# A change to a kernel

A Trainium2 kernel in raw Bass. Each change is traced through the code before it is run; then its result is given, and at the end why.

## The inputs

From the reference program:

~~~python
D_MODEL = 1024
BATCH = 1
SEQ = 512
DEPTH = 1
N_HEADS = 8
HEAD_DIM = 64
ATTN_WIDTH = N_HEADS * HEAD_DIM
KV_LATENT = 128
IDX_HEADS = 4
IDX_DIM = 32
TOPK_MAX = 256
Q_BLOCK = 128
ATTN_SCALE = HEAD_DIM ** -0.5
IDX_W_SCALE = (IDX_HEADS ** -0.5) * (IDX_DIM ** -0.5)
POOL_WINDOWS = (2, 4, 8, 16)
POOL_GROUPS = 4
POOL_GROUP_DIM = 128
POOL_WIDTH = POOL_GROUPS * POOL_GROUP_DIM
N_EXPERTS = 32
TOP_K = 4
D_FF = D_MODEL // 2
MOE_BLOCK = 512
SWIGLU_LIMIT = 7.0
SWIGLU_ALPHA = 1.702
RMS_EPS = 1e-6
COL_WIDTHS = (ATTN_WIDTH, KV_LATENT, IDX_HEADS * IDX_DIM, IDX_DIM, IDX_HEADS, POOL_WIDTH, D_MODEL, D_MODEL)
IN_WIDTH = sum(COL_WIDTHS)
SPLIT_OFFSETS = tuple(int(v) for v in np.cumsum(COL_WIDTHS)[:-1])
kernel_name = 'hybrid_dsa_pool_moe_adaln'
_drawn_inputs = setup_inputs
def setup_inputs(seed: int = 0) -> dict:
    key = jax.random.key(seed)
    ks = jax.random.split(key, 24)
    f32 = jnp.float32
    nrm = lambda k, shp, s: jax.random.normal(k, shp, f32) * s
    D = D_MODEL
    return {
        'x': nrm(ks[0], (BATCH, SEQ, D), 1.0),
        'c': nrm(ks[1], (BATCH, D), 1.0),
        'norm1_g': 1.0 + nrm(ks[2], (DEPTH, D), 0.05),
        'norm2_g': 1.0 + nrm(ks[3], (DEPTH, D), 0.05),
        'w_ada': nrm(ks[4], (DEPTH, D, 6 * D), 0.5 * D ** -0.5),
        'b_ada': nrm(ks[5], (DEPTH, 6 * D), 0.02),
        'w_in': nrm(ks[6], (DEPTH, D, IN_WIDTH), D ** -0.5),
        'kv_norm_g': 1.0 + nrm(ks[7], (DEPTH, KV_LATENT), 0.05),
        'w_uk': nrm(ks[8], (DEPTH, KV_LATENT, N_HEADS, HEAD_DIM), HEAD_DIM ** -0.5),
        'w_uv': nrm(ks[9], (DEPTH, KV_LATENT, N_HEADS, HEAD_DIM), KV_LATENT ** -0.5),
        'w_pool': nrm(ks[10], (DEPTH, POOL_GROUPS, POOL_GROUP_DIM, POOL_GROUP_DIM), POOL_GROUP_DIM ** -0.5),
        'pool_scale': 1.0 + nrm(ks[11], (DEPTH, POOL_WIDTH), 0.1),
        'w_a_up': nrm(ks[12], (DEPTH, ATTN_WIDTH, D), ATTN_WIDTH ** -0.5),
        'w_b_up': nrm(ks[13], (DEPTH, POOL_WIDTH, D), POOL_WIDTH ** -0.5),
        'w_out': nrm(ks[14], (DEPTH, D, D), D ** -0.5),
        'w_router': nrm(ks[15], (DEPTH, D, N_EXPERTS), D ** -0.5),
        'b_router': nrm(ks[16], (DEPTH, N_EXPERTS), 0.01),
        'w_gu': nrm(ks[17], (DEPTH, N_EXPERTS, D, 2 * D_FF), D ** -0.5),
        'b_gu': nrm(ks[18], (DEPTH, N_EXPERTS, 2 * D_FF), 0.02),
        'w_down': nrm(ks[19], (DEPTH, N_EXPERTS, D_FF, D), D_FF ** -0.5),
        'b_down': nrm(ks[20], (DEPTH, N_EXPERTS, D), 0.02),
        'final_g': 1.0 + nrm(ks[21], (D,), 0.05),
    }
def setup_inputs(seed=0):
    import zlib
    import numpy as np
    out = dict(_drawn_inputs(seed))
    spreads = {}
    factors = {'norm1_g': 2.991,
     'kv_norm_g': 4.879,
     'b_router': 11.006,
     'b_gu': 8.0,
     'b_down': 23.288,
     'norm2_g': 2.769}
    for name, (base, spread) in spreads.items():
        noise = np.random.default_rng([zlib.crc32(name.encode()), seed]).standard_normal(out[name].shape)
        drawn = base * np.exp(spread * noise) if base else spread * noise
        out[name] = __import__('jax').numpy.asarray(drawn.astype(out[name].dtype))
    for name, factor in factors.items():
        out[name] = (out[name] * factor).astype(out[name].dtype)
    return out
~~~

## The kernel

This version passes the check below. Parts that the changes do not touch are left out, as marked.

~~~python
import math
from contextlib import ExitStack
import concourse.bass as bass
from concourse import mybir
from concourse.alu_op_type import AluOpType as ALU
F32 = mybir.dt.float32
BF16 = mybir.dt.bfloat16
F32R = mybir.dt.float32r
U32 = mybir.dt.uint32
ACT = mybir.ActivationFunctionType
AX = mybir.AxisListType
P = 128
T, D = 512, 1024
C = T // P
KD = D // P
H, HD = 8, 64
# ... lines 17 to 23 left out
NE, TOPK, DFF = 32, 4, 512
KF = DFF // P
# ... lines 26 to 31 left out
COL_POOL = COL_TOK + TOKW
COL_GA = COL_POOL + PW
COL_GB = COL_GA + D
MASKED = -1e38
TAKEN = -3e38
HIDDEN = -1e30
NOWHERE = 4096.0
SLOTS = 96
NQ = 4
QW = D // NQ
# ... lines 42 to 49 stand in the diff
          slots=SLOTS):
    ctx = ExitStack()
    with ctx:
        def sb(name, shape, dt=F32):
            return ctx.enter_context(nc.sbuf_tensor(name, shape, dt))
        def sem(name):
            return ctx.enter_context(nc.semaphore(name))
        h2_dram = nc.dram_tensor("h2_rows", (T, D), F32).ap()
        y_dram = nc.dram_tensor("moe_rows", (T, D), F32).ap()
        ada_dram = nc.dram_tensor("ada_rows", (4, D), F32).ap()
# ... lines 60 to 62 left out
        small = sb("small", [P, 2048])
        apad = sb("apad", [P, PG, PAD + T])
        latent = sb("latent", [P, 2048])
        T3 = latent[:, 0:3 * T].rearrange("p (a t) -> p a t", a=3)
        ckv = latent[:, 3 * T:2048].rearrange("p (c l) -> p c l", c=C)
        wi = sb("wi", [P, C, IH])
        uvp = sb("uvp", [P, H, P])
        maskb = sb("maskb", [P, 1280])
# ... lines 71 to 101 left out
        sel3 = sb("sel3", [3 * NE, NE], BF16)
        WC = sb("WC", [P, NE])
        chosen = sb("chosen", [3 * NE, 2], BF16)
# ... lines 105 to 108 left out
        ps = ctx.enter_context(nc.psum_tensor("ps", [P, 8, CH], F32))
# ... lines 110 to 116 left out
        X = sb("X", [P, C, D])
# ... lines 118 to 128 left out
        h2 = [X[:, ch, :] for ch in range(C - 1)] + [apad_flat[:, PG * (PAD + T) - D:PG * (PAD + T)]]
# ... lines 130 to 142 left out
        ada_half = [small[0:97:32, 0:512], small[0:97:32, 1536:2048]]
# ... lines 144 to 147 left out
        uk = small[:, 0:512]
        ukT = area_b[:, 512:1024].rearrange("p (i t) -> p i t", i=4)
        wpool = small[:, 1536:2048].rearrange("p (g d) -> p g d", g=PG)
        relu = small[:, 512:1536].rearrange("p (i s) -> p i s", i=2)
        score = small[:, 0:512]
        bias_of = [maskb[:, 64 * ch * (ch + 1):64 * ch * (ch + 1) + P * (ch + 1)] for ch in range(C)]
# ... lines 154 to 166 left out
              for at in (2048, 4096)]
        b3 = maskb[0:3 * NE, 0:512].bitcast(BF16)
        braw = latent[0:3 * NE, 0:2 * T]
        bres = uvp[0:3 * NE, :, :].rearrange("p a t -> p (a t)")
        XG = apad_flat[:, 0:2 * SG * QW].rearrange("p (b g n) -> p b g n", b=2, g=SG)
        staged = [latent[:, 0:2 * T], n2b]
        xgT = [t.rearrange("p (k s) -> p k s", k=KD) for t in (mix[:, 0:KD * slots], natural[:, 0:KD * slots])]
        Y = mix[:, 1024:3072].rearrange("p (b d) -> p b d", b=2)
        up1, th, av = (t.rearrange("p (c q) -> p c q", c=3) for t in
# ... lines 176 to 182 stand in the diff
        combine = late[:, 0, :]
        place31 = late[0:slots, 1, 0:C]
        bdn = Y[P - NE:P, 1, :]
        fgb = late[:, 2:4, :].rearrange("p a t -> p (a t)")
        def ada_piece(j):
            return w_ada[0, :, j * CH:(j + 1) * CH].rearrange("(p k) n -> p k n", k=KD)
        def in_piece(at, width):
            return w_in[0, :, at:at + width].rearrange("(k p) n -> p k n", p=P)
        PIECES = ([("a", 0, ada_piece(0)), ("a", 2, ada_piece(2)), ("tok", 0, in_piece(COL_TOK, TOKW))]
                  + [("a", 1, ada_piece(1)), ("a", 3, ada_piece(3)), ("q", 0, in_piece(COL_Q, AW))]
                  + [("a", 4, ada_piece(4)), ("a", 5, ada_piece(5)), ("pool", 0, in_piece(COL_POOL, PW))]
                  + [("a", 6, ada_piece(6)), ("gb", 0, in_piece(COL_GB, CH)), ("a", 7, ada_piece(7))]
                  + [("a", 8, ada_piece(8)), ("a", 9, ada_piece(9)), ("gb", 1, in_piece(COL_GB + CH, CH))]
                  + [("a", 10, ada_piece(10)), ("a", 11, ada_piece(11))]
                  + [("wb", 0, w_b_up[0].rearrange("(k p) n -> p k n", p=P))]
                  + [("ga", i, in_piece(COL_GA + i * CH, CH)) for i in range(2)]
                  + [("wa", 0, w_a_up[0].rearrange("(k p) n -> p k n", p=P))]
                  + [("wo", i, w_out[0, :, i * CH:(i + 1) * CH].rearrange("(k p) n -> p k n", p=P))
                     for i in range(2)])
        slot_of = [0, 2, 0, 1, 3, 1] + [2, 0, 1] + [2, 0, 2] + [1, 2, 1] + [2, 2] + [0] + [2, 1] + [0] + [2, 1]
        before = [max((m for m in range(n) if slot_of[m] == slot_of[n]), default=None) for n in range(len(PIECES))]
# ... lines 204 to 214 left out
        JOBS = ([("sv", 0, "D")]
                + [("ada", 0, "A")] + [("xT", i, "A") for i in range(8)]
                + [("ada", 2, "A"), ("ada", 1, "A"), ("ada", 3, "A"), ("adac", 0, "D")]
                + [("tok", i, "D") for i in range(C)] + [("uk", 0, "A")] + [("tr", 0, "A"), ("tr", 1, "A")]
# ... lines 219 to 225 left out
        JOBS += [("L", i, "D") for i in range(4)] + [("gb", 0, "A"), ("ada", 7, "A")]
        for g in range(NGR):
# ... lines 228 to 230 left out
            if g < NGR - 1:
                JOBS += [("L", 4 * g + 4 + i, "D") for i in range(4)]
# ... lines 233 to 239 left out
            if g == 1:
                JOBS += [("row", 0, "D")]
            if g < 3:
                JOBS += [("ada", 8 + g, "A")]
        JOBS += [("B", m, "D") for m in range(KD)]
        JOBS += [("row", 1, "D")]
        JOBS += [("ga", 0, "A")]
        for m in range(KD):
            if m < KD - 1:
                JOBS += [("ga", m + 1, "A")]
            JOBS += [("A", m, "D")]
        JOBS += [("out", 2 * ch, "D") for ch in range(C)]
        JOBS += [("out", 2 * ch + 1, "D") for ch in range(C)]
        JOBS += [("h2T", i, "A") for i in range(6)]
        JOBS += [("rout", 0, "A"), ("rout", 1, "A"), ("rout", 2, "A"), ("h2T", 6, "A"), ("h2T", 7, "A"), ("rout", 3, "A"), ("rt", 0, "D"), ("rank", 0, "D"),
                 ("ix", 0, "D"), ("ix", 1, "D")]
        number = {(k, i): n for n, (k, i, _) in enumerate(JOBS)}
        emptied = [sum(1 for j in JOBS[:n + 1] if j[2] == JOBS[n][2]) for n in range(len(JOBS))]
        def bank(kind, i=0):
            return ps[:, (number[kind, i] - len(JOBS)) % 8, :]
# ... lines 260 to 269 left out
        job_done = sem("job_done")
        by_act, by_vec = sem("by_act"), sem("by_vec")
# ... lines 272 to 275 left out
        h2_out, y_begun = [sem("h2_out0"), sem("h2_out1")], [sem(f"y_begun{i}") for i in range(C)]
# ... lines 277 to 284 left out
        select_ok = sem("select_ok")
        max_ok, exp_ok, prob_ok = sem("max_ok"), sem("exp_ok"), sem("prob_ok")
        ss3_ok, h2_ok = sem("ss3_ok"), sem("h2_ok")
        nm_ok, ex_ok, wt_ok = sem("nm_ok"), sem("ex_ok"), sem("wt_ok")
        tok_ok, facts_ok, val_ok, rep_ok = sem("tok_ok"), sem("facts_ok"), sem("val_ok"), sem("rep_ok")
        staged_ok = sem("staged_ok")
        pool_steps, dve_steps = sem("pool_steps"), sem("dve_steps")
        up_ok, prod_ok = sem("up_ok"), sem("prod_ok")
        mask_ok, oh_ok, oh_used, idx_ok = sem("mask_ok"), sem("oh_ok"), sem("oh_used"), sem("idx_ok")
# ... lines 294 to 301 stand in the diff
        first_x_ok, xg_ok = sem("first_x_ok"), sem("xg_ok")
        actT_ok, y_ok = sem("actT_ok"), sem("y_ok")
        y_added = sem("y_added")
        narrow_done, y_left_ok, ov_nd = sem("narrow_done"), sem("y_left_ok"), sem("ov_nd")
        res_of = [sem(f"res{i}_of") for i in range(1, C)]
        bent_ok, res0_ok = sem("bent_ok"), sem("res0_ok")
        ov_go, ov_w, ov_oh, ov_ix, ov_idx, ov_xg = (sem("ov_" + n) for n in
                                                    ("go", "w", "oh", "ix", "idx", "xg"))
        ov_ch, ov_xt, ov_gu, ov_gt, ov_th, ov_av = (sem("ov_" + n) for n in
                                                    ("ch", "xt", "gu", "gt", "th", "av"))
        ov_at, ov_dn, ov_y, ov_add = (sem("ov_" + n) for n in ("at", "dn", "y", "add"))
        ov_rk, ov_i1, ov_up, ov_val, ov_rep = (sem("ov_" + n) for n in ("rk", "i1", "up", "val", "rep"))
        OVER = (T - 1) // slots
        moe_done, bd_ok, bd_in, fg_in = sem("moe_done"), sem("bd_ok"), sem("bd_in"), sem("fg_in")
        wtT_done, wtT_ok, yb_done = sem("wtT_done"), sem("wtT_ok"), sem("yb_done")
        place_ok, onehot_ok = sem("place_ok"), sem("onehot_ok")
        x2_ok, ss4_ok, res_ok, out_done = sem("x2_ok"), sem("ss4_ok"), sem("res_ok"), sem("out_done")
        def rows(dram):
            return dram.rearrange("(c p) d -> p c d", p=P)
        def spread(row, n=D):
# ... lines 322 to 349 stand in the diff
        BLOCKS = [(kind, m) for kind, count in (("q", 4), ("pool", PG), ("gb", KD), ("ga", KD)) for m in range(count)]
        block_no = {kb: n for n, kb in enumerate(BLOCKS)}
        turns = [(j[0], j[1]) for j in JOBS if (j[0], j[1]) in block_no or j[0] in ("B", "A")]
        turns += [("merged", k) for k in range(KD)]
        turn_no = {kb: n for n, kb in enumerate(turns)}
        wb_flat = wb_hl[:, :, :, :, :].rearrange("p b a k n -> p b a (k n)")
        def merged_part(k, a):
            return wb_flat[:, buffer_of(("merged", k)), a, 0:T]
        def w_out_part(k, a):
            return wb_flat[:, buffer_of(("merged", k)), a, T:T + CH]
        def buffer_of(kb):
            return turn_no[kb] % 2
        def buffer_free(eng, kb):
            if turn_no[kb] >= 2:
# ... lines 364 to 366 left out
                else:
                    eng.wait_ge(job_done, number[kind, m] + 1)
# ... lines 369 to 377 left out
        def _(sp):
            sp.dma_start(cnd[:, 0, :], c[0, :].rearrange("(p k) -> p k", k=KD)).then_inc(c_in, 16)
            sp.dma_start(X[:, :, :], rows(x[0])).then_inc(x_in, 16)
            sp.dma_start(sv[0:16, :], b_ada[0, 0:2 * D].rearrange("(r n) -> r n", n=P)).then_inc(sv_in, 16)
            sp.dma_start(sv[16:24, :], norm1_g[0].rearrange("(r n) -> r n", n=P)).then_inc(sv_in, 16)
            sp.dma_start(sv[24:28, :], pool_scale[0].rearrange("(r n) -> r n", n=P)).then_inc(sv_in, 16)
            def used(n):
                kind, i, _ = PIECES[n]
                if kind == "a":
                    sp.wait_ge(job_done, number["ada", i] + 1)
# ... lines 388 to 391 left out
                else:
                    sp.wait_ge(job_done, number[LAST_JOB[kind, i]] + 1)
            for n, (kind, i, src) in enumerate(PIECES):
                if before[n] is not None:
                    used(before[n])
                sp.dma_start(piece(kind, i), src).then_inc(piece_in[slot_of[n]], 16)
                if n == 4:
                    sp.dma_start(kvgb[:, :], spread(kv_norm_g[0], LAT)).then_inc(kvg_in, 16)
                if n == 5:
                    sp.dma_start(wr[:, :, :], w_router[0].rearrange("(p k) n -> p k n", k=KD)).then_inc(wr_in, 16)
                    sp.wait_ge(consts, 1)
                    sp.dma_start(br[0:NE, :], b_router[0].rearrange("(e o) -> e o", o=1)).then_inc(wr_in, 16)
# ... lines 404 to 468 stand in the diff
            for ch in range(C):
                if ch:
                    sp.wait_ge(res_of[ch - 1], 1)
                else:
                    sp.wait_ge(res_ok, 1)
                sp.dma_start(rows(out[0])[:, ch, :], res[:, ch, :]).then_inc(out_done, 16)
            sp.wait_ge(out_done, 16 * C)
        @block.gpsimd
        def _(pool):
# ... lines 478 to 512 left out
            link(nc.gpsimd.memset(sel3[:, :], 0.0))
            for part in range(3):
                link(nc.gpsimd.affine_select(out=sel3[:, :], in_=sel3[:, :], compare_op=ALU.not_equal, fill=1.0,
# ... lines 516 to 541 left out
            for g, w in enumerate(WINDOWS):
                block_low(block_no["pool", g] + 2)
                pool.wait_ge(by_act, emptied[number["pool", g]])
                if g == 0:
                    pool.wait_ge(job_done, number["qlat", H - 1] + 1)
# ... lines 547 to 558 left out
            pool.wait_ge(job_done, number["z", PG - 1] + 1)
            for half in range(2):
                pool.dma_start(ada_half[half],
                               b_ada[0, 2 * D:6 * D].rearrange("(r a n) -> r a n", r=4, a=2)[:, half, :]
# ... lines 563 to 565 left out
            pool.wait_ge(job_done, number["V", C - 1] + 1)
# ... lines 567 to 581 left out
            pool.wait_ge(by_vec, emptied[number["row", 1]])
# ... lines 583 to 590 left out
            pool.wait_ge(job_done, number["A", KD - 1] + 1)
            nc.gpsimd.memset(XG[:, :, :, :], 0.0).then_inc(xg_clear, 1)
            pool.wait_ge(xg_clear, 1)
            def begin_y(ch):
                pool.wait_ge(by_vec, emptied[number["out", 2 * ch + 1]])
                pool.dma_start(rows(y_dram)[:, ch, :], X[:, ch, :]).then_inc(y_begun[ch], 16)
            begin_y(0)
            for ch in range(C):
# ... lines 599 to 601 left out
                if ch >= 2:
                    pool.wait_ge(h2_out[ch % 2], 16)
                nc.gpsimd.tensor_copy(staged[ch % 2].rearrange("p (a k f) -> p k a f", a=NQ, k=KD),
                                      h2[ch].rearrange("p (k a f) -> p k a f", a=NQ, k=KD)).then_inc(staged_ok, 1)
                pool.wait_ge(staged_ok, ch + 1)
                pool.dma_start(rows(h2_dram)[:, ch, :], staged[ch % 2]).then_inc(h2_out[ch % 2], 16)
# ... lines 608 to 612 left out
            def gather(b, which, done):
                for g in range(SG):
                    pool.indirect_dma_start(out=XG[:, b, g, :], out_offset=None, in_=h2_quarters,
                                            in_offset=bass.IndirectOffsetOnAxis(ap=which(g), axis=0),
                                            bounds_check=last_quarter, oob_is_err=False).then_inc(done, 16)
            def scatter(b, which, done):
                pool.indirect_dma_start(out=y_dram, in_=Y[0:slots, b, :], in_offset=None,
                                        out_offset=bass.IndirectOffsetOnAxis(ap=which, axis=0),
                                        bounds_check=last_row, oob_is_err=False,
                                        compute_op=ALU.add).then_inc(done, 16)
# ... lines 623 to 633 left out
            for s_ in h2_out:
# ... lines 635 to 663 left out
            nc.gpsimd.tensor_tensor(attn[:, 0:D], Yin[:, 0, :], fgb, ALU.mult).then_inc(bent_ok, 1)
            pool.wait_ge(bent_ok, 1)
            pool.wait_ge(res0_ok, 1)
            nc.gpsimd.tensor_scalar(res[:, 0, :], attn[:, 0:D], rstd4[:, 0:1], None, ALU.mult).then_inc(res_ok, 1)
        @block.scalar
        def _(act):
# ... lines 670 to 674 left out
            def job(kind, i=0):
                act.wait_ge(job_done, number[kind, i] + 1)
# ... lines 677 to 681 left out
            for ch in range(C):
                link(nc.scalar.activation(xn[:, ch, :], X[:, ch, :], ACT.Square, accum_out=ss[:, ch:ch + 1]))
            nc.scalar.activation(ss, ss, ACT.Sqrt, scale=1.0 / D, bias=eps).then_inc(ss_ok, 1)
            act.wait_ge(rstd_ok, 1)
            for ch in range(C):
                nc.scalar.activation(xn[:, ch, :], X[:, ch, :], ACT.Copy,
# ... lines 688 to 712 left out
            act.wait_ge(job_done, number["ada", 3] + 1)
# ... lines 714 to 770 left out
            for g in range(NGR):
# ... lines 772 to 777 left out
                if g == NGR - 1:
                    act.wait_ge(job_done, number["L", 4 * NGR - 1] + 1)
# ... lines 780 to 806 left out
            act.wait_ge(job_done, number["B", KD - 1] + 1)
# ... lines 808 to 810 left out
            for m in range(KD):
                src = job("ga", m)
                if m >= 2:
                    act.wait_ge(by_vec, emptied[number["A", m - 2]])
# ... lines 815 to 817 left out
            for k in range(KD):
                front_came(act, "wo", 0)
                act.wait_ge(by_vec, emptied[number["A", k]])
# ... lines 821 to 832 left out
            for ch in range(C):
                act.wait_ge(by_vec, emptied[number["out", 2 * ch + 1]])
                link(nc.scalar.activation(sq, X[:, ch, :], ACT.Square, accum_out=ss3[:, ch:ch + 1]))
                nc.scalar.activation(ss3[:, ch:ch + 1], ss3[:, ch:ch + 1], ACT.Sqrt, scale=1.0 / D,
                                     bias=eps).then_inc(ss3_ok, 1)
            for ch in range(C - 1):
                h2T_copy(ch)
            for ch in range(C - 1):
                logits(ch)
            h2T_copy(C - 1)
            logits(C - 1)
            act.wait_ge(nm_ok, 1)
# ... lines 845 to 851 stand in the diff
            for e in range(NE - 1):
                if e:
                    act.wait_ge(av_ok, e)
                gate_sigmoid(e)
            act.wait_ge(wtT_done, 1)
            nc.scalar.activation(combine[P - NE:P, :], ps[P - NE:P, 7, :], ACT.Copy).then_inc(wtT_ok, 1)
            act.wait_ge(av_ok, NE - 1)
            gate_sigmoid(NE - 1)
            most = act.value_load(cmaxi[0:1, 0:1], min_val=0, max_val=T)
            with act.If(most > slots):
                with act.Fori(0, OVER) as r:
                    with act.Fori(0, NE) as e:
                        n = r * NE + e
                        act.wait_ge(ov_ix, n + 1)
                        nc.scalar.activation(chosen[:, 0:1], sel3[:, bass.ds(e, 1)], ACT.Copy).then_inc(ov_ch, 1)
                        act.wait_ge(ov_gu, n + 1)
# ... lines 868 to 870 left out
            for ch in range(C):
                act.wait_ge(x2_ok, ch + 1)
                link(nc.scalar.activation(res[:, ch, :], Yin[:, ch, :], ACT.Square, accum_out=ss4[:, ch:ch + 1]))
                nc.scalar.activation(ss4[:, ch:ch + 1], ss4[:, ch:ch + 1], ACT.Sqrt, scale=1.0 / D,
                                     bias=eps).then_inc(ss4_ok, 1)
        @block.vector
        def _(dve):
# ... lines 878 to 882 left out
            def job(kind, i=0):
                dve.wait_ge(job_done, number[kind, i] + 1)
# ... lines 885 to 894 left out
            v.tensor_copy(svT[:, :], job("sv")[:, 0:28]).then_inc(by_vec, 1)
            def modulation(half, done):
# ... lines 897 to 900 left out
                v.scalar_tensor_tensor(out=A1[:, at], in0=A1[:, at], scalar=1.0, in1=svT[:, 16 + 4 * half:20 + 4 * half],
                                       op0=ALU.add, op1=ALU.mult).then_inc(done, 1)
# ... lines 903 to 911 left out
            dve.wait_ge(by_vec, emptied[number["sv", 0]])
# ... lines 913 to 915 left out
            dve.wait_ge(by_act, emptied[number["xT", 7]])
# ... lines 917 to 919 left out
            modulation(1, by_vec)
            dve.wait_ge(by_vec, emptied[number["adac", 0]])
# ... lines 922 to 924 left out
            for ch in range(C):
                b_ = job("tok", ch)
                dve.wait_ge(ss2_ok, ch + 1)
                if ch >= 2:
                    dve.wait_ge(job_done, number["tr", ch - 2] + 1)
# ... lines 930 to 935 left out
                v.tensor_scalar(wi[:, ch, :], b_[:, 2 * P + IDIM:2 * P + IDIM + IH], IDX_SCALE, None,
                                ALU.mult).then_inc(by_vec, 1)
            dve.wait_ge(by_vec, emptied[number["tok", C - 1]])
            relus = [0]
            def select(ch, apart=False):
                n = P * (ch + 1)
                s = score[:, 0:n]
                for h in range(IH):
                    dve.wait_ge(by_act, emptied[number["idx", 4 * ch + h]])
# ... lines 945 to 971 left out
            def ada_rows(n):
                b_ = job("row", n)
                for j in range(4 * n + 4, 4 * n + 8):
                    r, half = (j - 4) // 2, (j - 4) % 2
                    row = small[32 * r:32 * r + 1, 1536 * half:1536 * half + CH]
                    last = v.tensor_tensor(row, b_[32 * (j % 4):32 * (j % 4) + 1, :], row, ALU.add)
                last.then_inc(by_vec, 1)
            last_scores = relu[:, 1, :]
            TAKES = (3, 3, 3, 3)
            def maxima(g):
                ch = g // 2
                n = P * (ch + 1)
                for i in range(4):
                    s = 4 * g + i
                    if g:
                        dve.wait_ge(job_done, number["PT", s - 4] + 1)
                    v.tensor_tensor_reduce(out=Lt[:, i, 0:n], in0=job("L", s)[:, 0:n], in1=bias_of[ch], scale=1.0,
                                           scalar=-3.0e38, op0=ALU.add, op1=ALU.max,
                                           accum_out=am[:, 0, s:s + 1]).then_inc(by_vec, 1)
                    dve.wait_ge(by_vec, emptied[number["L", s]])
# ... lines 992 to 1030 left out
            for m in range(KD):
                b_ = job("B", m)
                dve.wait_ge(by_act, emptied[number["gb", m]])
                v.scalar_tensor_tensor(out=mT[:, m, :], in0=mT[:, m, :], scalar=1.0, in1=b_, op0=ALU.add,
                                       op1=ALU.mult).then_inc(by_vec, 1)
# ... lines 1036 to 1047 left out
            for m in range(KD):
# ... lines 1049 to 1055 left out
                dve.wait_ge(by_act, emptied[number["ga", m]])
                t = relu[:, m % 2, :]
                link(v.scalar_tensor_tensor(out=t, in0=t, scalar=1.0, in1=b_, op0=ALU.add, op1=ALU.mult))
                v.tensor_tensor(mT[:, m, :], mT[:, m, :], t, ALU.add).then_inc(by_vec, 1)
# ... lines 1060 to 1067 left out
            def h2_rows(ch):
                dve.wait_ge(ss3_ok, ch + 1)
                link(v.reciprocal(rstd3[:, ch:ch + 1], ss3[:, ch:ch + 1]))
                link(v.scalar_tensor_tensor(out=natural, in0=X[:, ch, :], scalar=rstd3[:, ch:ch + 1], in1=A2b,
# ... lines 1072 to 1078 left out
            def x1_half(ch, half):
                b_ = job("out", 2 * ch + half)
                sl = slice(half * CH, (half + 1) * CH)
# ... lines 1082 to 1084 left out
                v.tensor_tensor(X[:, ch, sl], X[:, ch, sl], t, ALU.add).then_inc(by_vec, 1)
# ... lines 1086 to 1093 left out
            dve.wait_ge(by_vec, emptied[number["out", 2 * C - 1]])
            h2_rows(C - 1)
            v.tensor_copy(lg[:, :, 0:NE], job("rt")[:, 0:C * NE].rearrange("p (c e) -> p c e", c=C)).then_inc(by_vec, 1)
            dve.wait_ge(by_vec, emptied[number["rt", 0]])
# ... lines 1098 to 1108 left out
            def token_softmax():
                dve.wait_ge(ex_ok, C)
                link(v.tensor_tensor(wts[:, :, :], ex[:, :, :], mask[:, :, :], ALU.mult))
                link(v.reduce_sum(sm[:, 0, :], wts[:, :, :], axis=AX.X))
# ... lines 1113 to 1123 left out
            v.tensor_reduce(cmax[:, :], b_[:, C * NE:(C + 1) * NE], op=ALU.max, axis=AX.X)
# ... lines 1125 to 1127 left out
            v.tensor_scalar(rankm[:, :, :], rankm[:, :, :], -1.0, None, ALU.add).then_inc(by_vec, 1)
            dve.wait_ge(by_vec, emptied[number["rank", 0]])
            def activate(up_done, th_done, gate, prod, done, n):
                dve.wait_ge(*up_done)
                dve.wait_ge(*th_done)
                v.tensor_scalar(up1, ups, LIMIT + 1.0, 1.0 - LIMIT, ALU.min, ALU.max).then_inc(gate, 1)
                dve.wait_ge(gate, n)
                v.scalar_tensor_tensor(out=up1, in0=th, scalar=SIG_MAX, in1=up1, op0=ALU.min,
                                       op1=ALU.mult).then_inc(prod, 1)
                dve.wait_ge(prod, n)
                v.scalar_tensor_tensor(out=av, in0=gates, scalar=LIMIT, in1=up1, op0=ALU.min,
                                       op1=ALU.mult).then_inc(done, 1)
            def token_rows(b_, lo, n):
# ... lines 1141 to 1146 left out
                return v.reduce_sum(WC[0:slots, lo:lo + n], b_[0:slots, :, 3:6], axis=AX.X)
# ... lines 1148 to 1163 left out
            dve.wait_ge(h2_out[1], 8 * C)
# ... lines 1165 to 1169 left out
            def weigh_narrow(b, w, at=3):
                for j in range(4):
                    sl = slice(j * 2 * P, (j + 1) * 2 * P)
                    v.scalar_tensor_tensor(out=Y[SA:slots, b, sl], in0=ps[SB * j:SB * (j + 1), at + 1, 0:2 * P],
                                           scalar=WC[SA:slots, w:w + 1], in1=g2b[SA:slots, sl],
                                           op0=ALU.mult, op1=ALU.mult)
            def weigh_wide(b, w, done, at=3):
                for g in range(2):
                    sl = slice(g * CH, (g + 1) * CH)
                    v.scalar_tensor_tensor(out=Y[0:SA, b, sl], in0=ps[SA * g:SA * (g + 1), at, :], scalar=WC[0:SA, w:w + 1],
                                           in1=g2b[0:SA, sl], op0=ALU.mult, op1=ALU.mult).then_inc(done[g], 1)
            def weighted(e, b, reused=True, at=3):
                dve.wait_ge(narrow_done, e + 1)
# ... lines 1183 to 1208 stand in the diff
                    one_hot(g)
                if e + 1 < NE:
                    rows(e + 1)
                if e == 2:
                    dve.wait_ge(oh_used, NE // OHE)
                    token_rows(bank("ix", 1)[:, 6 * OHE:], 2 * OHE, NE - 2 * OHE).then_inc(val_ok, 1)
                if e == 3:
                    dve.wait_ge(rep_ok, 2)
                    quarter_rows(2 * OHE, NE - 2 * OHE)
                gated(e)
# ... lines 1219 to 1230 left out
            dve.wait_ge(job_done, number["rout", C - 1] + 1)
# ... lines 1232 to 1245 left out
            with dve.If(most > slots):
                with dve.Fori(0, OVER) as r:
# ... lines 1248 to 1250 left out
                    with dve.Fori(0, NE) as e:
                        n = r * NE + e
                        dve.wait_ge(ov_go, n + 1)
                        for ch in range(C):
                            last = v.tensor_scalar(oh[0][:, 0, ch, :], ranks[:, :], rankm[:, ch, bass.ds(e, 1)], None,
                                                   ALU.is_equal)
                        last = v.tensor_copy(ovf, facts[:, :, bass.ds(e, 1), :].rearrange("p c e a -> p c (e a)"))
# ... lines 1258 to 1261 left out
                        v.reduce_sum(WC[0:slots, 0:1], b_[0:slots, 3:6], axis=AX.X)
# ... lines 1263 to 1274 left out
                        activate((ov_gu, n + 1), (ov_th, n + 1), ov_up, ov_gt, ov_av, n + 1)
# ... lines 1276 to 1278 left out
                        dve.wait_ge(ov_dn, n + 1)
# ... lines 1280 to 1300 left out
        def _(pe):
            mm = nc.tensor.matmul
            def start(kind, i=0):
                n = number[kind, i]
                if n >= 8:
                    pe.wait_ge(by_act if JOBS[n - 8][2] == "A" else by_vec, emptied[n - 8])
# ... lines 1307 to 1313 left out
            def chain(out_, pairs, done=None, by=1, start_=True):
                for n, (a, b) in enumerate(pairs):
                    last = mm(out_, a, b, start=(n == 0 and start_), stop=(n == len(pairs) - 1))
                if done is not None:
                    last.then_inc(done, by)
                return last
            def emptied_by(kind, i=0):
                n = number[kind, i]
                pe.wait_ge(by_act if JOBS[n][2] == "A" else by_vec, emptied[n])
# ... lines 1323 to 1325 left out
            def ada_part(j):
# ... lines 1327 to 1329 left out
                for k in range(KD):
                    at = 32 * (k % 4)
                    last = mm(b_[at:at + 32, :], cnd[:, 2, k:k + 1].broadcast_to([P, 32]), w[:, k, :], start=(k < 4),
                              stop=(k >= 4), tile_position=(0, at))
# ... lines 1334 to 1386 left out
            def index_chunk(ch):
# ... lines 1388 to 1390 left out
                for h in range(IH):
                    b_ = start("idx", 4 * ch + h)
                    r = slice(IDIM * h, IDIM * (h + 1))
                    mm(b_[:, 0:P * (ch + 1)], qiT[r, ch * P:(ch + 1) * P], kiT[r, 0:P * (ch + 1)], start=True,
                       stop=True, tile_position=(IDIM * h, 0)).then_inc(job_done, 1)
# ... lines 1396 to 1411 left out
            for h in range(H):
# ... lines 1413 to 1415 left out
                mm(b_, ukT[r, h // 2, :], qT[r, h // 2, :], start=True, stop=True,
                   tile_position=(HD * (h % 2), 0)).then_inc(job_done, 1)
# ... lines 1418 to 1422 left out
            def ada_sums(n):
                b_ = start("row", n)
                for j in range(4 * n + 4, 4 * n + 8):
                    emptied_by("ada", j)
                    at = 32 * (j % 4)
                    last = mm(b_[at:at + 32, :], ones[:, 0:32], acc[j], start=True, stop=True, tile_position=(0, at))
# ... lines 1429 to 1442 left out
            for g in range(NGR):
# ... lines 1444 to 1465 left out
                if hh:
# ... lines 1467 to 1469 left out
                    for a in range(4):
                        for q in range(2):
                            at = HD * q
                            last = mm(b_[at:at + HD, a * P:(a + 1) * P], uvp[:, 2 * a + q, at:at + HD],
                                      o_latT[:, 2 * a + q, :], start=True, stop=True, tile_position=(0, at))
# ... lines 1475 to 1505 left out
            def router(ch):
# ... lines 1507 to 1510 left out
                for k in range(KD):
                    at = NE * (k % 4)
                    last = mm(b_[at:at + NE, 0:P], wr[:, k, :], h2T[:, k, ch * P:(ch + 1) * P], start=(k < 4),
                              stop=(k >= 4), tile_position=(0, at))
# ... lines 1515 to 1538 left out
            b_ = start("rt")
# ... lines 1540 to 1549 left out
                chain(b_[:, ch * NE:(ch + 1) * NE], [(onesb[:, :], maskh[:, k, :]) for k in range(ch)]
                      + [(tri[:, :], maskh[:, ch, :])])
            chain(b_[:, C * NE:(C + 1) * NE], [(onesb[:, :], maskh[:, k, :]) for k in range(C)], job_done)
            def up_all(b, bias, arrived, done, between={}):
                for g in range(SG):
                    for j in range(4):
                        mm(ps[SB * j:SB * (j + 1), g, 0:2 * P], bias.broadcast_to([3 * NE, SB]), b3_of[:, j, :, :],
                           start=True, stop=False, tile_position=(0, SB * j))
                for k in range(KD):
                    w = arrived(k)
# ... lines 1560 to 1567 stand in the diff
                return last
            def down_narrow(act, arrived, at=3):
                for k in range(KF):
# ... lines 1571 to 1577 stand in the diff
                for k in range(KF):
# ... lines 1579 to 1608 stand in the diff
                              start=True, stop=True, tile_position=(0, SB * a))
                return last
            def quarter_rows(lo, n):
                pe.wait_ge(val_ok, 1 if lo == 0 else 2)
                for g in range(SG):
                    last = quarter_copies(g, g * n, n, val[0:slots, lo:lo + n])
                last.then_inc(rep_ok, 1)
            def places(g):
                pe.wait_ge(oh_ok, g + 1)
                if g == 0:
# ... lines 1619 to 1638 left out
            def expert(e, groups=()):
                if e:
                    pe.wait_ge(xg_ok, e)
                    pe.wait_ge(av_ok, e)
# ... lines 1643 to 1660 left out
            for ch in range(C):
                last = mm(ps[P - NE:P, 7, ch * P:(ch + 1) * P], wts[:, ch, :], ident[:, :], start=True, stop=True,
                          tile_position=(0, P - NE))
# ... lines 1664 to 1670 left out
            with pe.If(most > slots):
                with pe.Fori(0, OVER) as r:
                    with pe.Fori(0, NE) as e:
                        n = r * NE + e
                        pe.wait_ge(ov_oh, n + 1)
                        for ch in range(C):
                            last = mm(ps[0:slots, 7, 0:6], oh[0][:, 0, ch, :], ovf[:, ch, :], start=(ch == 0), stop=(ch == C - 1))
                        last.then_inc(ov_ix, 1)
                        pe.wait_ge(ov_val, n + 1)
                        for g in range(SG):
                            last = quarter_copies(g, g, 1, val[0:slots, 0:1])
# ... lines 1682 to 1692 stand in the diff
            pe.wait_ge(onehot_ok, 1)
            pe.wait_ge(y_left_ok, NE)
            for ch in range(C):
                for half in range(2):
                    if half:
                        pe.wait_ge(y_ok, NE)
                    last = mm(ps[:, 2 * ch + half, :], combine[:, ch * P:(ch + 1) * P], Y[:, 1, half * CH:(half + 1) * CH],
                              start=True, stop=True)
                last.then_inc(yb_done, 1)
_INS = ['x', 'c', 'norm1_g', 'norm2_g', 'w_ada', 'b_ada', 'w_in', 'kv_norm_g', 'w_uk', 'w_uv', 'w_pool',
        'pool_scale', 'w_a_up', 'w_b_up', 'w_out', 'w_router', 'b_router', 'w_gu', 'b_gu', 'w_down', 'b_down',
        'final_g']
def kernel(**inputs):
# ... lines 1706 to 1715 left out
    args.append(nc.dram_tensor("out_0_dram", (1, T, D), F32, kind="ExternalOutput").ap())
# ... lines 1717 to 1719 left out
~~~

## The check

Each version is built for the chip and then run in the instruction-level simulator with its race detector on. The run must end, and the outputs must be finite and agree with the reference within bounds. A version can fail by a data race, a semaphore race, a deadlock, NaN or inf, wrong values, a read of memory that it has not written, or a refusal by the build. The simulator fills memory that was never written with NaN and refuses most reads of bytes that still belong to an earlier tile.

## Change 1, to the kernel above

~~~diff
--- before.py
+++ after.py
@@ -42,8 +42,8 @@
 SG = SLOTS // 32
 CH = 512
 SA, SB = 64, SLOTS - 64
-PER = 6
-PRE = 18
+PER = 3
+PRE = 8
 SIG_MAX = 1.0 / (1.0 + math.exp(-ALPHA * LIMIT))
 def trunk(nc, x, c, norm1_g, norm2_g, w_ada, b_ada, w_in, kv_norm_g, w_uk, w_uv, w_pool, pool_scale,
           w_a_up, w_b_up, w_out, w_router, b_router, w_gu, b_gu, w_down, b_down, final_g, out,
@@ -176,7 +176,7 @@
                        (mix[:, 3584:3584 + 3 * P], attn[:, 512:512 + 3 * P], attn[:, 1024:1024 + 3 * P]))
         actT = [attn[:, at:at + KF * slots].rearrange("p (k s) -> p k s", k=KF) for at in (0, 1536)]
         gates, ups = ps[:, 0:SG, 0:P], ps[:, 0:SG, P:2 * P]
-        b3_of = maskb[0:3 * NE, 0:512].bitcast(BF16).rearrange("p (n j f) -> p j n f", j=4, f=32)
+        b3_of = maskb[0:3 * NE, 0:512].bitcast(BF16).rearrange("p (n j f) -> p j n f", j=4, f=P)
         facts = maskb[:, 512:512 + C * NE * 3].bitcast(BF16).rearrange("p (c e a) -> p c e a", c=C, a=6)
         ovf = maskb[:, 1024:1024 + C * 3].bitcast(BF16).rearrange("p (c a) -> p c a", c=C)
         late = small[:, :].rearrange("p (a t) -> p a t", a=4)
@@ -294,8 +294,8 @@
         b3_ok = sem("b3_ok")
         act_chain, dve_chain, pool_chain = sem("act_chain"), sem("dve_chain"), sem("pool_chain")
         xg_in = [sem("xg_in0"), sem("xg_in1")]
-        half_in = [sem(f"half_in{i}") for i in range(PRE)]
-        half_used = sem("half_used")
+        block_in = [sem(f"block_in{i}") for i in range(PRE)]
+        blocks_used = sem("blocks_used")
         tx_done = sem("tx_done")
         first_ok = sem("first_ok")
         th_ok, av_ok = sem("th_ok"), sem("av_ok")
@@ -322,28 +322,21 @@
             return row.rearrange("(o n) -> o n", o=1).broadcast_to([P, n])
         def up_source(e, q):
             gu = w_gu[0, bass.ds(e, 1), :, :].rearrange("a (p k) n -> p (a k n)", k=KD)
-            return gu[:, q * PAIR:(q + 1) * PAIR]
-        def down_source(e, q):
-            dn = w_down[0, bass.ds(e, 1), :, :].rearrange("a (k p) n -> p (a k) n", k=KF)
-            return dn[:, 2 * q:2 * q + 2, :]
-        PAIR = 2 * D
+            return gu[:, q * BLOCK:(q + 1) * BLOCK]
+        def down_source(e):
+            return w_down[0, bass.ds(e, 1), :, :].rearrange("a (p k) n -> p (a k n)", k=KF)
+        BLOCK = 4 * D
         pairs = [area_b[:, :], area_a[:, :], ring[slot_of[NFP - 3]], hT[:, :, :].rearrange("p k t -> p (k t)"), ring3[:, :],
                  ring[slot_of[NFP - 2]], ring[slot_of[NFP - 1]]]
-        last_pair = X[:, :, :].rearrange("p c d -> p (c d)")
-        homes = ([t[:, i * PAIR:(i + 1) * PAIR] for t in pairs for i in range(2)] + [small[:, :], latent[:, :]]
-                 + [last_pair[:, i * PAIR:(i + 1) * PAIR] for i in range(2)])
-        kept = [i for i in range(PRE) if i != 2 * len(pairs)]
-        home_of = list(range(PRE)) + [kept[i % len(kept)] for i in range(NE * PER - PRE)]
+        homes = pairs + [X[:, :, :].rearrange("p c d -> p (c d)")]
         Yin = pairs[0].rearrange("p (c d) -> p c d", c=C)
         res = pairs[2].rearrange("p (c d) -> p c d", c=C)
-        def half_home(n):
-            return homes[home_of[n]]
-        def held_before(n):
-            return max(m for m in range(n) if home_of[m] == home_of[n])
+        def home(n):
+            return homes[n % PRE]
         def up_no(e, q):
-            return q if isinstance(e, int) and e == 0 else e * PER - 2 + q
-        def down_no(e, q):
-            return e * PER + (4 if isinstance(e, int) and e == NE - 1 else 8) + q
+            return q if e == 0 else e * PER - 1 + q
+        def down_no(e):
+            return e * PER + (2 if e == NE - 1 else 4)
         def front_came(eng, kind, i=0):
             n = place[kind, i]
             eng.wait_ge(piece_in[slot_of[n]], 16 * (slot_of[:n + 1].count(slot_of[n])))
@@ -404,65 +397,46 @@
             sp.wait_ge(job_done, number["ga", KD - 1] + 1)
             for ch in range(C):
                 sp.dma_start(X[:, ch, :], rows(x[0])[:, ch, :]).then_inc(rows_back[ch], 16)
-            def load_up(e, q, n):
-                sp.dma_start(half_home(n), up_source(e, q)).then_inc(half_in[home_of[n]], 16)
-            def load_down(e, q, n):
-                sp.dma_start(half_home(n).rearrange("p (k n) -> p k n", k=2), down_source(e, q)).then_inc(half_in[home_of[n]], 16)
-            load_up(0, 0, 0)
-            load_up(0, 1, 1)
-            load_up(0, 2, 2)
-            load_up(0, 3, 3)
+            def load_up(e, q):
+                n = up_no(e, q)
+                sp.dma_start(home(n), up_source(e, q)).then_inc(block_in[n % PRE], 16)
+            def load_down(e):
+                n = down_no(e)
+                sp.dma_start(home(n), down_source(e)).then_inc(block_in[n % PRE], 16)
+            load_up(0, 0)
+            load_up(0, 1)
             used(NFP - 3)
-            load_up(1, 0, 4)
-            load_up(1, 1, 5)
+            load_up(1, 0)
             sp.wait_ge(job_done, number["A", KD - 1] + 1)
-            load_up(1, 2, 6)
-            load_up(1, 3, 7)
+            load_up(1, 1)
             used(NFP - 2)
-            load_down(0, 0, 8)
-            load_down(0, 1, 9)
-            load_up(2, 0, 10)
-            load_up(2, 1, 11)
+            load_down(0)
+            load_up(2, 0)
             used(NFP - 1)
-            load_up(2, 2, 12)
-            load_up(2, 3, 13)
-            sp.wait_ge(by_vec, emptied[number["out", 2 * C - 1]])
-            load_down(1, 0, 14)
-            sp.wait_ge(job_done, number["rt", 0] + 1)
-            sp.wait_ge(h2_out[0], 8 * C)
-            load_down(1, 1, 15)
+            load_up(2, 1)
             sp.wait_ge(tx_done, 1)
             for s_ in y_begun:
                 sp.wait_ge(s_, 16)
-            load_up(3, 0, 16)
-            load_up(3, 1, 17)
-            def refill_up(e, q):
-                n = up_no(e, q)
-                sp.wait_ge(half_used, held_before(n) + 1)
-                load_up(e, q, n)
-            def refill_down(e, q):
-                n = down_no(e, q)
-                sp.wait_ge(half_used, held_before(n) + 1)
-                load_down(e, q, n)
+            load_down(1)
             for e in range(3, NE):
-                for q in range(2 if e == 3 else 0, 4):
-                    refill_up(e, q)
                 for q in range(2):
-                    refill_down(e - 1, q)
+                    sp.wait_ge(blocks_used, up_no(e, q) - PRE + 1)
+                    load_up(e, q)
+                sp.wait_ge(blocks_used, down_no(e - 1) - PRE + 1)
+                load_down(e - 1)
                 if e == 5:
                     sp.dma_start(bdn, b_down[0]).then_inc(bd_in, 16)
                     sp.dma_start(fgb, spread(final_g)).then_inc(fg_in, 16)
-            for q in range(2):
-                refill_down(NE - 1, q)
+            sp.wait_ge(blocks_used, down_no(NE - 1) - PRE + 1)
+            load_down(NE - 1)
             most = sp.value_load(cmaxi[0:1, 0:1], min_val=0, max_val=T)
             with sp.If(most > slots):
                 with sp.Fori(0, OVER) as r:
                     with sp.Fori(0, NE) as e:
                         sp.wait_ge(ov_go, r * NE + e + 1)
-                        for q in range(4):
-                            sp.dma_start(half_home(q), up_source(e, q)).then_inc(ov_w, 16)
                         for q in range(2):
-                            sp.dma_start(half_home(4 + q).rearrange("p (k n) -> p k n", k=2), down_source(e, q)).then_inc(ov_w, 16)
+                            sp.dma_start(home(q), up_source(e, q)).then_inc(ov_w, 16)
+                        sp.dma_start(home(2), down_source(e)).then_inc(ov_w, 16)
             sp.wait_ge(moe_done, 1)
             for ch in range(C):
                 sp.dma_start(Yin[:, ch, :], rows(y_dram)[:, ch, :]).then_inc(rows_back[ch], 16)
@@ -845,7 +819,7 @@
             for ch in range(C):
                 nc.scalar.activation(ex[:, ch, :], lg[:, ch, 0:NE], ACT.Exp, bias=nm1[:, ch:ch + 1]).then_inc(ex_ok, 1)
             def gate_sigmoid(e):
-                act.wait_ge(half_used, up_no(e, 3) + 1)
+                act.wait_ge(blocks_used, up_no(e, 1) + 1)
                 nc.scalar.activation(th, gates, ACT.Sigmoid, scale=ALPHA).then_inc(th_ok, 1)
             act.wait_ge(tx_done, 1)
             nc.scalar.activation(xgT[0], turned(4), ACT.Copy).then_inc(first_x_ok, 1)
@@ -1183,26 +1157,26 @@
                 if reused:
                     dve.wait_ge(y_added, e * 16 - 16)
                 weigh_narrow(b, e, at)
-                dve.wait_ge(half_used, down_no(e, 1) + 1)
+                dve.wait_ge(blocks_used, down_no(e) + 1)
                 weigh_wide(b, e, (y_left_ok, y_ok), at)
             def turn_act(b, done):
                 v.transpose(actT[b].rearrange("p k (g s) -> p g k s", g=SG),
-                            av.rearrange("p g (k f) -> p g k f", k=KF)).then_inc(done, 1)
+                            av.rearrange("p g (f k) -> p g k f", k=KF)).then_inc(done, 1)
             def turn_rows(b, done):
                 v.transpose(xgT[b].rearrange("p k (g s) -> p g k s", g=SG),
                             XG[:, b, :, :].rearrange("p g (k f) -> p g k f", k=KD)).then_inc(done, 1)
             def gated(e):
-                activate((half_used, up_no(e, 3) + 1), (th_ok, e + 1), up_ok, prod_ok, av_ok, e + 1)
+                activate((blocks_used, up_no(e, 1) + 1), (th_ok, e + 1), up_ok, prod_ok, av_ok, e + 1)
                 dve.wait_ge(av_ok, e + 1)
                 if e > 1:
-                    dve.wait_ge(half_used, down_no(e - 2, 1) + 1)
+                    dve.wait_ge(blocks_used, down_no(e - 2) + 1)
                 turn_act(e % 2, actT_ok)
             def rows(e):
                 dve.wait_ge(xg_in[e % 2], (e + 1) // 2 * 16 * SG)
                 if e == 1:
                     dve.wait_ge(tx_done, 1)
                 else:
-                    dve.wait_ge(half_used, up_no(e - 2, 3) + 1)
+                    dve.wait_ge(blocks_used, up_no(e - 2, 1) + 1)
                 turn_rows(e % 2, xg_ok)
             def expert(e, b, reused=True, groups=()):
                 for g in groups:
@@ -1560,8 +1534,8 @@
                     for g in range(SG):
                         for j in range(4):
                             last = mm(ps[SB * j:SB * (j + 1), g, 0:2 * P], xgT[b][:, k, SB * g:SB * (g + 1)],
-                                      w[:, k % 2, j, :, :], start=False, stop=(k == KD - 1), tile_position=(0, SB * j))
-                    if done is not None and k % 2:
+                                      w[:, k % 4, j, :, :], start=False, stop=(k == KD - 1), tile_position=(0, SB * j))
+                    if done is not None and k % 4 == 3:
                         last.then_inc(done, 1)
                     if k in between:
                         between[k]()
@@ -1571,7 +1545,7 @@
                     w = arrived(k)
                     for j in range(4):
                         last = mm(ps[SB * j:SB * (j + 1), at + 1, 0:2 * P], act[:, k, SA:slots],
-                                  w[:, k % 2, 2 * P * j:2 * P * (j + 1)], start=(k == 0), stop=(k == KF - 1),
+                                  w[:, k, 2 * P * j:2 * P * (j + 1)], start=(k == 0), stop=(k == KF - 1),
                                   tile_position=(0, SB * j))
                 return last
             def down_wide(act, home, done, at=3):
@@ -1579,30 +1553,30 @@
                     w = home(k)
                     for g in range(2):
                         last = mm(ps[SA * g:SA * (g + 1), at, :], act[:, k, 0:SA],
-                                  w[:, k % 2, g * CH:(g + 1) * CH], start=(k == 0), stop=(k == KF - 1),
+                                  w[:, k, g * CH:(g + 1) * CH], start=(k == 0), stop=(k == KF - 1),
                                   tile_position=(0, SA * g))
-                    if done is not None and k % 2:
+                    if done is not None and k == KF - 1:
                         last.then_inc(done, 1)
                 return last
             def up_view(n):
-                return half_home(n).rearrange("p (k n j f) -> p k j n f", k=2, j=4, f=32)
+                return home(n).rearrange("p (k n j f) -> p k j n f", k=4, n=2, j=4, f=P)
             def down_view(n):
-                return half_home(n).rearrange("p (k n) -> p k n", k=2)
+                return home(n).rearrange("p (k n) -> p k n", k=KF)
             def came(n):
-                pe.wait_ge(half_in[home_of[n]], 16 * home_of[:n + 1].count(home_of[n]))
+                pe.wait_ge(block_in[n % PRE], n // PRE * 16 + 16)
             def up(e, between={}):
                 def arrived(k):
-                    if k % 2 == 0:
-                        came(up_no(e, k // 2))
-                    return up_view(up_no(e, k // 2))
-                up_all(e % 2, sel3[:, e:e + 1], arrived, half_used, between)
+                    if k % 4 == 0:
+                        came(up_no(e, k // 4))
+                    return up_view(up_no(e, k // 4))
+                up_all(e % 2, sel3[:, e:e + 1], arrived, blocks_used, between)
             def down(e, at=3):
                 def arrived(k):
-                    if k % 2 == 0:
-                        came(down_no(e, k // 2))
-                    return down_view(down_no(e, k // 2))
+                    if k == 0:
+                        came(down_no(e))
+                    return down_view(down_no(e))
                 down_narrow(actT[e % 2], arrived, at).then_inc(narrow_done, 1)
-                down_wide(actT[e % 2], lambda k: down_view(down_no(e, k // 2)), half_used, at)
+                down_wide(actT[e % 2], lambda k: down_view(down_no(e)), blocks_used, at)
             def quarter_copies(g, at, n, values):
                 for a in range(NQ):
                     last = mm(ps[SB * a:SB * (a + 1), 5, at:at + n], ident[0:slots, SB * g:SB * (g + 1)], values,
@@ -1682,11 +1656,11 @@
                         last.then_inc(ov_rep, 1)
                         pe.wait_ge(ov_ch, n + 1)
                         pe.wait_ge(ov_xt, n + 1)
-                        pe.wait_ge(ov_w, n * 96 + 96)
-                        up_all(0, chosen[:, 0:1], lambda k: up_view(k // 2), None).then_inc(ov_gu, 1)
+                        pe.wait_ge(ov_w, n * 48 + 48)
+                        up_all(0, chosen[:, 0:1], lambda k: up_view(k // 4), None).then_inc(ov_gu, 1)
                         pe.wait_ge(ov_at, n + 1)
-                        down_narrow(actT[0], lambda k: down_view(4 + k // 2))
-                        down_wide(actT[0], lambda k: down_view(4 + k // 2), None).then_inc(ov_dn, 1)
+                        down_narrow(actT[0], lambda k: down_view(2))
+                        down_wide(actT[0], lambda k: down_view(2), None).then_inc(ov_dn, 1)
                 pe.wait_ge(ov_y, OVER * NE)
             pe.wait_ge(wtT_ok, 1)
             pe.wait_ge(bd_ok, 1)
~~~

### Trace

1. Hunks in order.
 - Constants: `PER` 6 to 3, `PRE` 18 to 8.
 - `b3_of`: view of `maskb` with `f=P` in place of `f=32`.
 - Semaphores: `block_in[8]` and `blocks_used` replace `half_in[18]` and `half_used`.
 - Homes and numbering: `BLOCK = 4 * D`, `homes = pairs + [X]`, `home`, `up_no`, `down_no`; `small` and `latent` are no longer homes; `down_source` becomes `"(p k)"`.
 - SP: initial loads, refill loop, overflow loads.
 - ACT: `gate_sigmoid` wait.
 - DVE: waits in `weighted`, `gated`, `rows`; `turn_act` input view `(f k)`.
 - PE: `up_all`, `down_narrow`, `down_wide`, the views, `came`, `up`, `down`, overflow waits and views.

2. Numbering. `up_no(0,q)` = 0, 1. `up_no(1,q)` = 2, 3. `down_no(0)` = 4. `up_no(2,q)` = 5, 6. `down_no(1)` = 7. `up_no(3,q)` = 8, 9, `down_no(2)` = 10. Middle, e = 16: ups 47, 48, then `down_no(15)` = 49. End: `up_no(31,q)` = 92, 93, `down_no(30)` = 94, `down_no(31)` = 93 + 2 = 95. All 96 numbers occur once, in the order up(e+1), down(e), which is the order the old numbers encoded (ups of 1 at 4..7, down of 0 at 8, 9).

3. Does `blocks_used` count the same thing? `up_all` increments at `k % 4 == 3`, so at k = 3 and 7: two. `down_wide` increments at `k == KF - 1`: one, and `down_narrow` precedes it without `done`. Three per expert, 96 in all. After up(0) the value is 2 = `up_no(0,1) + 1`; after down(0) it is 5 = `down_no(0) + 1`; after down(31) it is 96. The increment is on the last matmul of the block, and the Trainium skill (TensorE) states that matmuls complete in program order, so all reads of that home precede it.

4. Refills: n = 8 goes to home 0 and waits `blocks_used >= 1`; n = 10 goes to home 2 and waits 3; n = 49 waits 42; n = 95 waits 88. Each is exactly the release of block n - 8. Could the wait starve? Block 8 needs only block 0 consumed, and 0..7 are all issued before the loop. Down(1), block 7, waits `tx_done` and `y_begun`; the old loads 16, 17 of expert 3 waited for those too. Is `tx_done` before up(0)? ACT waits it before writing `xgT[0]`, the operand of up(0), so it cannot depend on down(1). No cycle.

5. `came(n)`: n = 7 waits `block_in[7] >= 16`, n = 15 waits 32, n = 95 waits 95 // 8 * 16 + 16 = 192, the twelfth load of that home. Could a later load's partial increments meet an earlier wait? Load n + 8 is issued only after block n is used, and that follows PE's wait for n. One DMA is in flight per semaphore, so the partial-count hazard that the Trainium skill (DMA) describes does not arise.

6. Initial home contents. Home 0 and 1 (`area_b`, `area_a`) load where the old halves 0..3 did. Home 2 follows `used(NFP - 3)`, home 3 (`hT`) follows job A 7, homes 4 and 5 follow `used(NFP - 2)`, home 6 follows `used(NFP - 1)`. These match the old halves 4/5, 6/7, 8..11, 12/13 one for one.

7. Home 7 is `X`. The removed waits were `by_vec` for out, `rt`, and `h2_out[0]`. Is any still needed for X? Readers include the `y_dram` copies (covered by `y_begun`, all four), the Pool staging copies of `h2[ch]`, ACT squares, DVE and the PE transposes. `tx_done` follows the turned first gather; Pool waits each semaphore of `h2_out` first, as `for s_ in h2_out:` begins, and staging ends before those DMAs. The ACT squares release `ss3_ok`, on which DVE `h2_rows` depends, on which the staged rows depend. PE's h2T and router jobs stand before the gather's turn in PE order. The lines of `tx_done` itself are left out, but the old loads 16/17 protected X with the same final pair. Of the removed waits, the ones for `small` and `latent` lose their object, as nothing is loaded there now.

8. `fgb` goes into `small[:, 1024:2048]` at e = 5. The SP has by then waited `blocks_used >= 9` for down_no(4) = 16. That requires expert 0 and 1 through DVE, far after `relu`, `wpool` and the out jobs. Formerly the weights were written there even earlier. Closed.

9. Shapes. `up_source` slices 4096 of 8 * 1024 = 8192 columns: k 0..3 or 4..7, and `w[:, k % 4, ...]` picks k within it. The view is 4 * 2 * 4 * 128 = 4096. `down_source` gives 4 * 1024 = 4096. `home` needs each member of `pairs` to be 4096 wide. `area_b` must be, as `Yin` takes D = 1024 columns for four chunks; `res` shows it for `pairs[2]`, a ring slot; `hT` is KD * T; X is 4 * 1024. The allocations of `area_a` and `ring3` are left out; nothing printed shows another width, and the old code took exactly two halves of each.

10. Feature order, the main risk. Weight column = n * 512 + j * 128 + f, n in 0..1. For group j the moving operand `w[:, k % 4, j, :, :]` is [P, 2, 128] = 256 columns, landing at n * 128 + f. So columns 0:128 are gate features j * 128 + f and 128:256 the up features of the same index. `gates` and `ups` fit. `b3_of` of 1024 bf16 columns gives n = 2 in the same order, so the bias meets its own feature.

11. `turn_act`: is the activation then permuted against the down weights? `av` column c = f * 4 + k. The 32x32 transpose for fixed k moves group j, lane f to partition 32j + f. Its feature is j * 128 + 4f + k = 4 * (32j + f) + k = 4p + k. `down_source` with `"(p k)"` puts row 4p + k at partition p, slot k, and both down loops read `act[:, k]` with `w[:, k]`. Check p = 37, k = 2: j = 1, f = 5, feature 128 + 22 = 150; row 4 * 37 + 2 = 150. They agree. All three pieces changed together.

12. Is the strided transpose input legal? Per partition it is g step 128 count 3, k step 1 count 4, f step 4 count 32: three free dimensions, fp32, SBUF, and the output already had three. Blocks are 32 wide and start on partition quadrants. The Trainium skill states only the 32x32 block form and no unit-step demand. The moving matmul operand has steps 512 and 1, both within a partition's row.

13. Reuse waits. `rows(2)` waits `up_no(0,1) + 1` = 2 before rewriting `xgT[0]`; `rows(31)` waits `up_no(29,1) + 1` = 88. `gated(2)` waits `down_no(0) + 1` = 5 before `actT[0]`; `gated(31)` waits `down_no(29) + 1` = 92. `weighted(31)` waits 96. ACT for e = 31 waits 94. None exceeds what PE will have posted.

14. Overflow: three DMAs of 16 per trip give 48, matched by `n * 48 + 48`. Views 0, 1 by `k // 4` and 2 for down match the loads. Homes 0..2 last held blocks 88..90, all used before the expert loop ends. `up_no` is not called with a register there. `down_wide`'s parameter named `home` does not reach `down_view`, which closes over the outer function.

15. Weighing. Counts, homes and waits close, and the layout changes cancel exactly. The riskiest new access is the stride-4 transpose together with `"(p k)"` in `down_source`, closed by feature 4p + k on both sides. Remaining doubt lies in the unseen widths of `area_a` and `ring3` and in unprinted uses of old names. The forecast is that it passes.

Verdict before the run: it passes the check (chance of passing: 90 in 100).

### Result

The version failed with a data race.

~~~text
RaceCondition: Single-core race (core 0)
WRITE(X) without proper synchronization with prior op READ(X) which is Pool instruction #119, but this WRITE is only synchronized with Pool instructions through #116. The current op is SDMA packets on HWDGE queue of SP (qSPDynamicHW) engines 0,1,2,3,4,5,6,7,8,9,10,11,12,13,14,15 (#42 on engine 0).
Prior Instruction I-584 :  PL TensorCopy wait:S[h2_out0]>=16 out=[dt.float32@latent_set:[[2048, 128], [32, 8], [256, 4], [1, 32]]] in=[dt.float32@X_set+2048:[[4096, 128], [1, 1024]]]  update:S[staged_ok]++1
Current Instruction I-124 :  SP DMACopy wait:S[y_begun3]>=16 out=[dt.float32@X_set:[[4096, 128], [1, 4096]]] in=[dt.float32@in_w_down_dram_set+524288:[[4096, 128], [1, 4096]]] queue=qSPDynamicHW mode=Copy oob_is_err=True cce_op=AluOpType.bypass single_packet=False ant_dge_precooked=True  update:S[block_in7]+=16
~~~

## Trying a fix

The current operation is `load_down(1)`: block 7 fills all of `X` and raises `block_in7`. The prior one, Pool #119, reads `X_set+2048`, which is `h2[2]`, into `staged[0]` in `latent`. SP is ordered after Pool only through #116. Step 7 took `tx_done` to imply that staging had ended; the message refutes that. `y_begun3` covers the DMA's own read, and likely `begin_y(3)` is issued before chunk 2's copy. The removed `sp.wait_ge(h2_out[0], 8 * C)` stood before the `latent` load but also protected `X`. Chunks 0 and 2 each add 16, so 32 follows copy 2 and its DMA. That wait must return before block 7; copy 3 reads `apad_flat`, and copy 1 precedes copy 2 on Pool.

~~~diff
--- before.py
+++ after.py
@@ -415,4 +415,5 @@
             used(NFP - 1)
             load_up(2, 1)
+            sp.wait_ge(h2_out[0], 8 * C)
             sp.wait_ge(tx_done, 1)
             for s_ in y_begun:
~~~

At 32, `h2_out[0]` has counted the DMA that Pool issued after waiting for the staging copy of chunk 2, so block 7 can no longer overwrite that read. The staging work needs nothing from block 7, and the original SP order held the same wait, so a deadlock is unlikely. No memory is added. What remains is a fault hidden behind this race: the stride-4 transpose input, or an ordering on `small` that the dropped loads once supplied. Chance of passing: 86 in 100.

The patched version passed the check.

The run confirms that the order on `h2_out[0]` closes the race and that no second fault shows; the patched version was not run on a chip. The patch cures the fault and keeps the change whole. It also holds block 7 until the two DMAs into `h2_dram` have landed, which the reads of `X` alone do not need. The wait could equally stand directly before `load_down(1)`. The lines that place `begin_y(3)` are left out; the message supports the "likely", since the write waited on `y_begun3` and was still ordered with Pool only through #116, before copy #119.

## Why change 1 failed

The deciding rule, from the Trainium skill (the big picture, GPSIMD): engines run in parallel and synchronize only through semaphores, and an instruction's completion gates what waits on its semaphore, directly or through a chain of waits. Before the change, SP's own wait on `h2_out[0]` stood earlier in its stream than old loads 16 and 17, so SP's program order carried it over to `X`. A chip is exposed to weights being staged as h2 rows; how often is not run.

The trace in hindsight. Step 7 went wrong. It did ask whether the removed waits were needed for `X`, and closed on "`tx_done` follows the turned first gather", which no printed line supports. Printed counts speak against it: `rows(e)` waits `(e + 1) // 2 * 16 * SG`, so expert 2 needs just 48 on `xg_in[0]`, one gather. Expert 0 therefore has no gather on that semaphore, and the Pool waits under `for s_ in h2_out:` give SP no order through `tx_done`.

Also false is "the old loads 16/17 protected X with the same final pair": SP runs in order, and the `h2_out[0]` wait stood before that pair. Calling the removed waits objectless once `small` and `latent` were no longer homes overlooked that one wait can guard two buffers. Step 15 repeats the error in "Counts, homes and waits close": the waits for home 7 did not close, and the doubt it names lies elsewhere.

The block numbers and counts of steps 2 to 5 and the 4p + k feature order of step 11 hold; the patched version passed with them unchanged.

To carry over. When a load is dropped together with the wait in front of it, list every later write from that engine which the wait also ordered, and for each reader of the overwritten buffer find a remaining order, directly or through a chain of waits, from the end of its read to the write.
